# Rescheduling of the output projection's evictions, x loads, early transposes and side splits

A Trainium2 kernel in raw Bass, reviewed for correctness before it was run.

## The reference

~~~python
import jax, jax.numpy as jnp
from jax import lax
import numpy as np
D_MODEL = 2048
BATCH = 1
SEQ = 512
DEPTH = 1
GRID_W = 64
PLE_DIM = 256
HG_HEADS = 8
HG_DK = 128
HG_DV = 128
HG_W = HG_HEADS * HG_DK
HG_CHUNK = 64
NA_HEADS = 8
NA_HD = 128
NA_W = NA_HEADS * NA_HD
NA_KH = 8
NA_KW = 16
N_IN = 5 * HG_W + 4 * NA_W + 2 * D_MODEL
EPS = 1e-6
NEG = -1e30
F_MIN = 1e-6
kernel_name = "hybrid_hgrn2_natten_gated_encoder"
_SPLITS = [HG_W, 2 * HG_W, 3 * HG_W, 4 * HG_W, 5 * HG_W,
           5 * HG_W + NA_W, 5 * HG_W + 2 * NA_W, 5 * HG_W + 3 * NA_W,
           5 * HG_W + 4 * NA_W, 5 * HG_W + 4 * NA_W + D_MODEL]
def _rms(x, g):
    xf = x.astype(jnp.float32)
    y = xf * lax.rsqrt(jnp.mean(xf * xf, axis=-1, keepdims=True) + EPS)
    return (y * g.astype(jnp.float32)).astype(x.dtype)
def _gla_scan(q, k, v, logf):
    B, S, H, dk = q.shape
    C = HG_CHUNK
    n = S // C
    def to_chunks(a):
        return a.astype(jnp.float32).reshape(B, n, C, H, a.shape[-1]).transpose(1, 0, 3, 2, 4)
    qc, kc, vc, gc = to_chunks(q), to_chunks(k), to_chunks(v), to_chunks(logf)
    tri = jnp.tril(jnp.ones((C, C), dtype=bool))
    def step(state, xs):
        qb, kb, vb, gb = xs
        b = jnp.cumsum(gb, axis=-2)
        o_inter = jnp.einsum('bhtk,bhkv->bhtv', qb * jnp.exp(b), state)
        diff = b[:, :, :, None, :] - b[:, :, None, :, :]
        decay = jnp.exp(jnp.where(tri[:, :, None], diff, NEG))
        att = jnp.einsum('bhtk,bhsk,bhtsk->bhts', qb, kb, decay)
        o_intra = jnp.einsum('bhts,bhsv->bhtv', att, vb)
        b_last = b[:, :, -1:, :]
        new_state = state * jnp.exp(b_last[:, :, 0, :, None]) + jnp.einsum(
            'bhsk,bhsv->bhkv', kb * jnp.exp(b_last - b), vb)
        return new_state, o_inter + o_intra
    s0 = jnp.zeros((B, H, dk, v.shape[-1]), jnp.float32)
    _, out = lax.scan(step, s0, (qc, kc, vc, gc))
    return out.transpose(1, 0, 3, 2, 4).reshape(B, S, H, v.shape[-1])
def _hgrn2_bidir(q_raw, i_raw, z_fwd, z_bwd, lb_fwd, lb_bwd):
    B, S, _ = q_raw.shape
    q = jax.nn.silu(q_raw).reshape(B, S, HG_HEADS, HG_DK)
    v = i_raw.reshape(B, S, HG_HEADS, HG_DV)
    def gates(z, lb):
        z = z.astype(jnp.float32).reshape(B, S, HG_HEADS, HG_DK)
        lb = lb.reshape(HG_HEADS, HG_DK)
        f = lb + (1.0 - lb) * jax.nn.sigmoid(z)
        logf = jnp.log(jnp.maximum(f, F_MIN))
        k = (1.0 - lb) * jax.nn.sigmoid(-z)
        return k, logf
    kf, gf = gates(z_fwd, lb_fwd)
    kb, gb = gates(z_bwd, lb_bwd)
    o_f = _gla_scan(q, kf, v, gf)
    rev = lambda a: jnp.flip(a, axis=1)
    o_b = rev(_gla_scan(rev(q), rev(kb), rev(v), rev(gb)))
    return o_f + o_b
def _neighbourhood_attention(q, k, v, rpb):
    B, S, H, hd = q.shape
    rows = S // GRID_W
    kh = min(NA_KH, rows)
    kw = NA_KW
    r = jnp.arange(rows)
    r_start = jnp.clip(r - kh // 2, 0, rows - kh)
    ridx = r_start[:, None] + jnp.arange(kh)[None, :]
    c = jnp.arange(GRID_W)
    c_start = jnp.clip(c - kw // 2, 0, GRID_W - kw)
    col_in = (c[None, :] >= c_start[:, None]) & (c[None, :] < c_start[:, None] + kw)
    qg = q.reshape(B, rows, GRID_W, H, hd)
    kg = k.reshape(B, rows, GRID_W, H, hd)[:, ridx]
    vg = v.reshape(B, rows, GRID_W, H, hd)[:, ridx]
    s = jnp.einsum('brqhd,brakhd->brhqak', qg, kg).astype(jnp.float32) * (hd ** -0.5)
    row_off = ridx - r[:, None] + (NA_KH - 1)
    col_off = jnp.clip(c[None, :] - c[:, None] + (NA_KW - 1), 0, 2 * NA_KW - 2)
    bias = rpb.astype(jnp.float32)[:, row_off[:, None, :, None], col_off[None, :, None, :]]
    bias = bias.transpose(1, 0, 2, 3, 4)
    s = jnp.where(col_in[None, None, None, :, None, :], s + bias[None], NEG)
    pr = jax.nn.softmax(s.reshape(B, rows, H, GRID_W, kh * GRID_W), axis=-1).reshape(s.shape)
    o = jnp.einsum('brhqak,brakhd->brqhd', pr.astype(v.dtype), vg)
    return o.reshape(B, S, H * hd)
def setup_inputs(seed: int = 0) -> dict:
    key = jax.random.key(seed)
    ks = jax.random.split(key, 16)
    n = jax.random.normal
    f32 = jnp.float32
    return {
        "x": n(ks[0], (BATCH, SEQ, D_MODEL), f32),
        "p": n(ks[1], (DEPTH, BATCH, SEQ, PLE_DIM), f32),
        "norm_g": 1.0 + 0.02 * n(ks[2], (DEPTH, D_MODEL), f32),
        "w_in": n(ks[3], (DEPTH, D_MODEL, N_IN), f32) * D_MODEL ** -0.5,
        "hgrn_lb": n(ks[4], (DEPTH, 2, HG_W), f32),
        "hgrn_onorm": 1.0 + 0.02 * n(ks[5], (DEPTH, HG_DV), f32),
        "na_qnorm": 1.0 + 0.02 * n(ks[6], (DEPTH, NA_HD), f32),
        "na_knorm": 1.0 + 0.02 * n(ks[7], (DEPTH, NA_HD), f32),
        "na_rpb": 0.02 * n(ks[8], (DEPTH, NA_HEADS, 2 * NA_KH - 1, 2 * NA_KW - 1), f32),
        "w_branch_a": n(ks[9], (DEPTH, HG_W, D_MODEL), f32) * HG_W ** -0.5,
        "w_branch_b": n(ks[10], (DEPTH, NA_W, D_MODEL), f32) * NA_W ** -0.5,
        "w_out": n(ks[11], (DEPTH, D_MODEL, D_MODEL), f32) * D_MODEL ** -0.5,
        "ple_norm": 1.0 + 0.02 * n(ks[12], (DEPTH, D_MODEL), f32),
        "w_ple_gate": n(ks[13], (DEPTH, D_MODEL, D_MODEL), f32) * D_MODEL ** -0.5,
        "w_ple": n(ks[14], (DEPTH, PLE_DIM, D_MODEL), f32) * PLE_DIM ** -0.5,
    }
def reference(x, p, norm_g, w_in, hgrn_lb, hgrn_onorm, na_qnorm, na_knorm, na_rpb,
              w_branch_a, w_branch_b, w_out, ple_norm, w_ple_gate, w_ple):
    B, S, _ = x.shape
    lbp = jax.nn.softmax(hgrn_lb.astype(jnp.float32), axis=0)
    lower = jnp.cumsum(lbp, axis=0) - lbp[0:1]
    for i in range(DEPTH):
        h = _rms(x, norm_g[i])
        u = h @ w_in[i]
        (hq, hi, hf_fwd, hf_bwd, hgate, nq, nk, nv, ngate, m_a, m_b) = jnp.split(u, _SPLITS, axis=-1)
        oa = _hgrn2_bidir(hq, hi, hf_fwd, hf_bwd, lower[i, 0], lower[i, 1])
        oa = _rms(oa, hgrn_onorm[i]).reshape(B, S, HG_W).astype(x.dtype)
        ya = (oa * jax.nn.silu(hgate)) @ w_branch_a[i]
        q = _rms(nq.reshape(B, S, NA_HEADS, NA_HD), na_qnorm[i])
        k = _rms(nk.reshape(B, S, NA_HEADS, NA_HD), na_knorm[i])
        v = nv.reshape(B, S, NA_HEADS, NA_HD)
        ob = _neighbourhood_attention(q, k, v, na_rpb[i])
        yb = (ob * jax.nn.silu(ngate)) @ w_branch_b[i]
        y = jax.nn.sigmoid(m_a) * ya + jax.nn.sigmoid(m_b) * yb
        x = x + y @ w_out[i]
        g = jax.nn.sigmoid(_rms(x, ple_norm[i]) @ w_ple_gate[i])
        x = x + (p[i] @ w_ple[i]) * g
    return x
_drawn_inputs = setup_inputs
def setup_inputs(seed=0):
    import zlib
    import numpy as np
    out = dict(_drawn_inputs(seed))
    spreads = {}
    factors = {'norm_g': 6.518,
     'hgrn_onorm': 24.705,
     'na_qnorm': 8.0,
     'na_knorm': 8.0,
     'na_rpb': 100.382,
     'ple_norm': 200.0,
     'w_ple_gate': 31.584,
     'p': 6.245,
     'w_ple': 6.248}
    for name, (base, spread) in spreads.items():
        noise = np.random.default_rng([zlib.crc32(name.encode()), seed]).standard_normal(out[name].shape)
        drawn = base * np.exp(spread * noise) if base else spread * noise
        out[name] = __import__('jax').numpy.asarray(drawn.astype(out[name].dtype))
    for name, factor in factors.items():
        out[name] = (out[name] * factor).astype(out[name].dtype)
    return out
~~~

## The kernel before

This version passed the check below.

Parts that the change does not touch are left out, as marked.

~~~python
from contextlib import ExitStack
import concourse.bass as bass
from concourse import mybir
ALU = mybir.AluOpType
ACT = mybir.ActivationFunctionType
F32 = mybir.dt.float32
F32R = mybir.dt.float32r
U32 = mybir.dt.uint32
AX = mybir.AxisListType
P = 128
RING = 3
AHEAD = 2
GRID_W, KH, KW = 64, 8, 16
CHUNK = 128
LEVELS = (64, 32, 16, 8)
BASE = 8
NL = len(LEVELS) + 2
EPS, F_MIN, NEG = 1e-6, 1e-6, -1e30
HQ, HF, HB, HI, HG, NQ, NK, NV, NG = range(9)
def build_kernel(nc, x, p, norm_g, w_in, hgrn_lb, hgrn_onorm, na_qnorm, na_knorm, na_rpb,
                 w_branch_a, w_branch_b, w_out, ple_norm, w_ple_gate, w_ple, out):
    S, D = x.shape[1], x.shape[2]
    HW = w_branch_a.shape[1]
    H = HW // P
    PLE = p.shape[3]
    NT, KT, PT = S // P, D // P, PLE // P
    NR, NC = 2 * KH - 1, 2 * KW - 1
    ROWS = S // GRID_W
    assert S == 512 and D == 2048 and H == 8 and ROWS == KH and PT == 2
    SCALE = float(P) ** -0.5
    QC, KC = GRID_W // NT, 2 * KW
    KEY_COL = [min(max(QC * t - KW // 2, 0), GRID_W - KC) for t in range(NT)]
    V_COL = sorted({c + b * (KC // 2) for c in KEY_COL for b in range(2)})
    KIND = [0, 1, 1, 2]
    PITCH = 2 * KC
    COL = [0, 2 * HW, 3 * HW, HW, 4 * HW, 5 * HW, 6 * HW, 7 * HW, 8 * HW]
    MA, MB = 9 * HW, 9 * HW + D
    TILES = [HQ, HF, HB, HG, NQ, NK, NG]
    TA = {j: n + 1 for n, j in enumerate(TILES)}
    NJ, NU = len(TILES), 2 * len(TILES)
    STEPS = 18
    STEP_UNIT = {i: n for n, i in enumerate(i for i in range(STEPS) if i not in (8, 10, 14, 16))}
    SPLIT_AT = {i - (i in (9, 11, 15, 17)): n for i, n in STEP_UNIT.items()}
    U_MERGE = H * NU
    U_BRANCH = U_MERGE + 8
    U_OUT = U_BRANCH + 2 * KT
    PLAIN = 8
    BLOCKS = [(m, n) for m in range(2) for n in range(4, KT, 2)]
    LOOPS = len(BLOCKS) // 3
    P_ROWS = PLAIN + 7 * len(BLOCKS)
    GROUPS = 2
    P_ALL = P_ROWS + 28 * GROUPS
    OUT_GROUPS, OUT_STEPS = 2, 28
    U_PLE = U_OUT + OUT_STEPS * OUT_GROUPS
    PLE_UNITS, PLE_PW = 9, 6
    TURN_EARLY = 6
    DREAD = {HQ: 1, HG: 2, NQ: 3, NK: 4, NG: 5}
# ... lines 58 to 67 left out
    z_dram = nc.dram_tensor("z_dram", [2 * H, P, S], F32, kind="Internal").ap()
    val_dram = [nc.dram_tensor(n, [S, HW], F32, kind="Internal").ap() for n in ("val_dram", "nv_dram")]
    gate_dram = nc.dram_tensor("gate_dram", [2, KT, P, S], F32, kind="Internal").ap()
    rpb_dram = nc.dram_tensor("rpb_dram", [H, QC * NR * PITCH], F32, kind="Internal").ap()
    with ExitStack() as ctx:
        ctx.enter_context(nc.allow_non_contiguous_dma(reason="norm weights, one element per partition"))
        def sb(name, shape, dt=F32, where=ctx):
            return where.enter_context(nc.sbuf_tensor(name, shape, dt))
        def sem(name):
            return ctx.enter_context(nc.semaphore(name))
# ... lines 78 to 102 left out
        mm_ps = ctx.enter_context(nc.psum_tensor("mm_ps", [P, 3, 512], F32))
        ax_ps = ctx.enter_context(nc.psum_tensor("ax_ps", [P, 5, 512], F32))
# ... lines 105 to 235 left out
        p_landed, p_turned, p_hi_done, p_lo_done = (sem(n) for n in ("p_landed", "p_turned", "p_hi_done", "p_lo_done"))
        pn_in, x2_turned, h2_hi, h2_lo, x2_sq, ss_sum = (
            sem(n) for n in ("pn_in", "x2_turned", "h2_hi", "h2_lo", "x2_sq", "ss_sum"))
        rstd_root, rstd_ready, pw_ready = (sem(n) for n in ("rstd_root", "rstd_ready", "pw_ready"))
        g_ready, gp_ready, res_ready, out_stored = (sem(n) for n in ("g_ready", "gp_ready", "res_ready", "out_stored"))
        ORDER = (len(LEVELS), NL - 1, *range(len(LEVELS)))
        START_SPLIT, START_ROOT = {0: 0, 8: 1, 24: 2}, {4: 2, 12: 3}
        MS_BANK = (2, 0, 1)
        POOL_STEPS = 20 + 3 * (len(LEVELS) - 1)
        block = ctx.enter_context(nc.Block())
        class Units:
# ... lines 247 to 252 left out
            def loads(self, i):
                return self.num(i) - (OUT_STEPS * OUT_GROUPS if self.first + i >= U_PLE else 0)
            def raw_slot(self, i):
                return self.loads(i) % RING
# ... lines 257 to 270 left out
        def split_hi(act, us, i):
# ... lines 272 to 275 left out
            else:
                act.wait_ge(unit_done, us.num(i) - (RING - 1))
            nc.scalar.activation(w_hi[:, s, :], w_raw[:, r, :], ACT.Copy).then_inc(hi_done, 1)
        def split_lo(dve, us, i):
# ... lines 280 to 283 left out
            else:
                dve.wait_ge(unit_done, us.num(i) - (RING - 1))
            nc.vector.tensor_tensor(w_lo[:, s, :], w_raw[:, r, :],
                                    w_hi[:, s, :].bitcast(F32), ALU.subtract).then_inc(lo_done, 1)
        def acts(i, j):
            return tuple(a[:, 8 * j:8 * j + 8, i * (S // 2):(i + 1) * (S // 2)] for a in (act_hi, act_lo))
        P_SIDE = [(0, 0), (0, 1), 1, 2, (1, 1), 3, 4]
        S_COUNT = {3: 1, 2: 2, 1: 3, 4: 4}
        P_QUARTER = [0, 1, 0, 0, 1, 2, 3]
        Q_DONE = [4, 4, 5, 6]
        T_COUNT = {2: 1, 3: 2, 4: 3, 5: 4}
# ... lines 295 to 316 left out
        ROW_SIDE = [(0, 0), (0, 1), 1, 2, (1, 1), 3, 4]
        ROW_PAIR = {0: 0, 1: 1, 2: 2, 3: 3, 5: 0, 6: 1, 4: 3}
        ROW_AT = {row_unit(j): j for j in range(28)}
        ROW_SUMS = {**{8 + n: n + 1 for n in range(8)}, **{(18, 19, 22, 23)[n]: 9 + n for n in range(4)}, **{24 + n: 13 + n for n in range(4)}}
# ... lines 321 to 327 left out
        STREAM_UNIT = {row_stream(j): j for j in range(28) if row_unit(j)[0]}
# ... lines 329 to 369 left out
                                    q_hi[:, i % RING, :].bitcast(F32), ALU.subtract).then_inc(qlo_done, 1)
        def feature(n):
            return n // 2 + 8 * (n % 2)
        LATE_TILES = {1: (6, 7), 2: (8, 9, 10, 11), 3: (12, 13), 4: (14, 15)}
        O_PAIR = {0: 0, 1: 1, 2: 2, 3: 3, 6: 1, 5: 0, 4: 3}
        SY_AT = {2: 1, 3: 2, 6: 3, 5: 4}
        def o_bank(u, t):
            n = 2 * O_PAIR[u] + t
            return mm_ps[:, n, :] if n < 3 else ax_ps[:, n - 3, :]
        def pieces(ap):
            return ap.rearrange("p (a b) -> p a b", b=S // 2)
        def x2_block(g, t, j):
            if g == 0:
# ... lines 383 to 402 left out
        def h2_bank(k):
            if k < TURN_EARLY:
                return ax_ps[:, 1 + k % 2, :]
            return ax_ps[:, 1 + (k - TURN_EARLY + 2) % 4, :]
        def o_wait_raw(eng, g, j):
            slot, n = row_load(GROUPS + g, j)[:2]
            eng.wait_ge(r_ready[slot], 16 * n)
        def o_hi(act, g, j):
            num = U_OUT + OUT_STEPS * g + j
            if j in ROW_SUMS:
                act.wait_ge(o_sum, 16 * g + ROW_SUMS[j])
            else:
                o_wait_raw(act, g, j)
            act.wait_ge(unit_done, num - 2)
            nc.scalar.activation(w_hi[:, num % RING, :], o_slots[row_slot(j)], ACT.Copy).then_inc(hi_done, 1)
        def o_lo(dve, g, j):
            num = U_OUT + OUT_STEPS * g + j
            dve.wait_ge(hi_done, num + 1)
            dve.wait_ge(unit_done, num - 2)
            nc.vector.tensor_tensor(w_lo[:, num % RING, :], o_slots[row_slot(j)],
                                    w_hi[:, num % RING, :].bitcast(F32), ALU.subtract).then_inc(lo_done, 1)
# ... lines 424 to 437 left out
        ST = [dict(q=slice(CHUNK, S), k=slice(0, S - CHUNK)), dict(q=slice(0, S - CHUNK), k=slice(CHUNK, S))]
        FEED = [[0, 1, 2], [3, 2, 1]]
# ... lines 440 to 452 left out
        def acc_full(eng, us, c, t):
            if t < NT - 1:
                eng.wait_ge(acc_done, c * (NT - 1) + (t + 1))
            else:
                eng.wait_ge(unit_done, us.num(PLE_UNITS))
        def branch_of(i):
            return (i % 2, i // 2) if i < 4 else (i // 2, i % 2)
# ... lines 460 to 474 left out
        def _(sp):
# ... lines 476 to 614 left out
            def o_fetch(g, j):
                slot, n, kh, nh, kp = row_load(g, j)
                first = U_OUT + OUT_STEPS * g
                if g == 0 and slot in (0, 1):
                    sp.wait_ge(y_ready, KT - 1 + slot)
                elif g == 0 and j in (3, 5, 7):
                    sp.wait_ge(lo_done, U_OUT - 2 + (j - 3) // 2)
                elif g == 0 and j < 8:
                    sp.wait_ge(zb_ready, H)
# ... lines 624 to 626 left out
                else:
                    n_ = row_stream(j) - 4
                    o = STREAM_UNIT[n_ % 24]
                    base, sums = (first, 16 * g) if n_ >= 0 else (first - OUT_STEPS, 16 * g - 16)
                    if o < 8:
                        sp.wait_ge(lo_done, base + o + 1)
# ... lines 633 to 639 left out
                sp.dma_start(dst, wo_v[:, k0:k0 + 2, c:c + 512]).then_inc(r_ready[slot], 16)
            for g in range(OUT_GROUPS):
                for j in range(OUT_STEPS):
                    o_fetch(g, j)
                    if g == 0 and j == 3:
                        bring_gates(sp, KT - 1)
                    if g == 0 and j == 9:
                        sp.dma_start(pn_c[:, :], pn_v).then_inc(pn_in, 16)
            def ple_load(us, i, c):
                cols_ = slice(c * 512, (c + 1) * 512)
                k = ple_k(i)
                load_w(sp, us, i, wp_v[:, :, cols_] if i == PLE_PW else wg_v[:, k:k + 2, cols_])
            def store_out(c):
                for t in range(NT):
# ... lines 654 to 664 left out
        def _(pool):
# ... lines 666 to 725 left out
            def key_sides(h, d):
                pool.wait_ge(key_ready, 2 * h + (d + 1))
                for n, l in enumerate(ORDER):
                    pool.wait_ge(dec_ready, 12 * h + (6 * d + n + 1))
                    if l < len(LEVELS):
# ... lines 731 to 736 left out
            def head(h):
# ... lines 738 to 743 left out
                for kind in range(3):
                    d = (KIND.index(kind) * QC - KEY_COL[KIND.index(kind)])
                    v = bias[:, :, KW - d:KW - d + KC].rearrange("p a j -> p j a")
                    w = m_win[:, kind, :].rearrange("p (j a) -> p j a", a=1).to_broadcast([P, KC, KH])
                    nc.gpsimd.tensor_tensor(bias_w[:, kind], v, w, ALU.add).then_inc(bias_ready, 1)
            head(0)
            for h in range(1, H):
                head(h)
            pool.wait_ge(za_stored, 16 * (H - 1))
            pool.wait_ge(za_part, H)
            for q in range(H):
                if q == 2:
                    pool.wait_ge(normed, 3 * H)
                    pool.dma_start(z_dram[H - 1], z_a[:, :]).then_inc(za_last, 16)
                if q == 3:
# ... lines 759 to 765 left out
                    pool.wait_ge(zb_last, 16)
                if q >= 2:
                    pool.wait_ge(z_lo_done, 2 * (q - 1))
                pool.dma_start(back[:, q % 2], z_dram[2 * q:2 * q + 2].rearrange("f p s -> p f s")).then_inc(z_in[q % 2], 16)
            pool.wait_ge(sy_lo_done, 2)
            for t in range(NT):
                pool.dma_start(x2a[:, t, :], x_v[:, t, 0:1024]).then_inc(xo_in[t], 16)
            pool.wait_ge(sy_lo_done, 4)
            pool.wait_ge(o_ev, 6)
            for t in range(NT):
                k = 4 * (t % 2)
                pool.dma_start(act_x[:, t // 2, k:k + 4, S // 2:S],
                               x_v[:, t, 1024:2048].rearrange("p (a b) -> p a b", b=S // 2)).then_inc(xo_in[t], 16)
            pool.wait_ge(unit_done, U_OUT + OUT_STEPS + 24)
            pool.dma_start(p_in[:, :, :], p_v).then_inc(p_landed, 16)
        @block.scalar
        def _(act):
            A = nc.scalar.activation
# ... lines 784 to 806 left out
            def plain_gate(g):
# ... lines 808 to 810 left out
                A(g_out[:, g % 2, :], plain_bank(g), ACT.Sigmoid).then_inc(g_out_ready, 1)
            def sum_hi(n, t, done):
                act.wait_ge(s_sum, done)
                A(s_hl[:, n - 1, :, 0], t[:, :, :], ACT.Copy).then_inc(s_hi_done, 1)
            plain_hi(act, 3)
# ... lines 816 to 914 left out
            def tile(h, j):
                n = NJ * h + TILES.index(j)
                ps = mm_ps[:, n % 3, :]
                act.wait_ge(unit_done, 2 * n + 2)
                if j in (HF, HB):
                    A(logf[:, :], ps, ACT.Sigmoid)
# ... lines 921 to 984 left out
            for h in range(1, H):
                head(h)
            def merge_gate(n, b, slot, done):
                act.wait_ge(unit_done, done)
                A(g_ab[:, slot, b, :], mm_ps[:, b, :], ACT.Sigmoid).then_inc(gate_ready, 1)
            def z_hi_tiles(k0, k1):
# ... lines 991 to 1023 left out
            def sy_hi(n):
                act.wait_ge(unit_done, U_OUT)
                act.wait_ge(sy_sum, 32)
                A(sy_hl[:, n - 1, :, 0], sy_source(n), ACT.Copy).then_inc(sy_hi_done, 1)
            def o_copy(g):
                act.wait_ge(unit_done, U_OUT + OUT_STEPS * g + 7)
                if g == 0:
                    act.wait_ge(a_lo_done, KT)
                    act.wait_ge(sy_sum, 32)
                else:
                    act.wait_ge(o_ev, 22 * g - 2)
                for t in range(2):
                    A(o_u[t], o_bank(0, t), ACT.Copy).then_inc(o_p1, 1)
            def token_squares(g, n):
                t, j = n // 2, n % 2
                num = 8 * g + n
                act.wait_ge(o_ev, 22 * g + 22)
                if num:
                    act.wait_ge(x2_sq, num)
                A(pieces(junk[:, :]), x2_block(g, t, j), ACT.Square, accum_out=ssq[:, 2 * g + j, t:t + 1]).then_inc(x2_sq, 1)
            def h2_hi_tile(k):
                act.wait_ge(x2_turned, k + 1)
                if k == 0:
                    act.wait_ge(pn_in, 16)
                if k == 8:
                    act.wait_ge(unit_done, U_PLE)
                A(h2_tile(0, k), pieces(h2_bank(k)), ACT.Copy, scale=pn_c[:, k:k + 1]).then_inc(h2_hi, 1)
            for g in range(OUT_GROUPS):
                for j in range(2 if g == 0 else 0, OUT_STEPS):
                    o_hi(act, g, j)
                    if g == 0 and j in (3, 4, 6, 8):
                        sy_hi({3: 1, 4: 2, 6: 4, 8: 3}[j])
                    if g == 0 and j == 3:
                        y_hi(KT - 1)
                    if j == 10:
                        o_copy(g)
                    if g == 1 and 4 <= j < 12:
                        token_squares(0, j - 4)
                    if g == 1 and 20 <= j < 20 + TURN_EARLY:
                        h2_hi_tile(j - 20)
            def p_hi_tile(k):
                act.wait_ge(p_turned, k + 1)
                A(p_hi[:, k, :], ax_ps[:, 1 + k, :], ACT.Copy).then_inc(p_hi_done, 1)
            for i in range(AHEAD):
                split_hi(act, Units(U_PLE), i)
            for c in range(4):
                us = Units(U_PLE + PLE_UNITS * c)
                for i in range(PLE_UNITS):
                    if c < 3 or i + AHEAD < PLE_UNITS:
                        split_hi(act, us, i + AHEAD)
                    if c == 0 and i == 1:
                        for k in range(PT):
                            p_hi_tile(k)
                    if c == 0 and i in LATE_TILES:
                        for k in LATE_TILES[i]:
                            h2_hi_tile(k)
                    if c == 0 and 4 <= i < 8:
                        token_squares(1, 2 * i - 8)
                        token_squares(1, 2 * i - 7)
                    if c == 0 and i == 8:
                        act.wait_ge(ss_sum, 3)
# ... lines 1085 to 1092 left out
        def _(dve):
            TT, STT, TS = nc.vector.tensor_tensor, nc.vector.scalar_tensor_tensor, nc.vector.tensor_scalar
# ... lines 1095 to 1112 left out
            HALF = {n: v.bitcast(F32) for (i, j) in ((0, 0), (0, 1), (1, 0), (1, 1))
                    for n, v in zip((f"hi{i}{j}", f"lo{i}{j}"), acts(i, j))}
            def half_sum(n, o, a, b, op):
                if n:
                    dve.wait_ge(s_sum, n)
                TT(o, a, b, op).then_inc(s_sum, 1)
            def sum_lo(n, t, done):
                dve.wait_ge(s_hi_done, done)
                TT(s_hl[:, n - 1, :, 1], t, s_hl[:, n - 1, :, 0].bitcast(F32), ALU.subtract).then_inc(s_lo_done, 1)
            v1, v2 = t1[:, :, :], t2[:, :, :]
# ... lines 1123 to 1148 left out
            def evict(r, b, u):
                done = r * 21 + 7 * b
                dve.wait_ge(p_unit, p_num(r, b, u) + 1)
                c = c_out[:, b % 3]
# ... lines 1153 to 1158 left out
                if u == 3:
                    TT(u_2[:, :], p_bank(3), p_1[:, :], ALU.add).then_inc(p_evict, 1)
                    dve.wait_ge(p_evict, done + 2)
                    TT(u_4[:, :], p_bank(2), u_2[:, :], ALU.add).then_inc(p_evict, 1)
                if u == 5:
                    TT(u_3[:, :], p_bank(5), u_2[:, :], ALU.add).then_inc(p_evict, 1)
                    dve.wait_ge(p_evict, done + 4)
                    TT(c[:, 1, hi], p_bank(2), u_3[:, :], ALU.add).then_inc(p_evict, 1)
                    TT(c[:, 0, hi], p_bank(4), u_3[:, :], ALU.add).then_inc(p_evict, 1)
                if u == 6:
                    dve.wait_ge(p_evict, done + 3)
                    TT(c[:, 1, lo], p_bank(6), u_4[:, :], ALU.add).then_inc(p_evict, 1)
            def pre_blocks(r, is_first=False):
# ... lines 1172 to 1204 left out
            def row_evict(g, n):
                last = P_ROWS + 28 * g
                done = 14 * g
                for t in range(2):
                    if n == 0:
# ... lines 1210 to 1220 left out
                    elif n == 2:
                        dve.wait_ge(r_evict, done + 3 + t)
                        TT(r_u[:, 1, t, :], row_bank(2, t), r_u[:, 0, t, :], ALU.add).then_inc(r_evict, 1)
                    elif n == 3:
                        dve.wait_ge(p_unit, last + 23)
                        dve.wait_ge(r_evict, done + 5 + t)
                        if g:
                            dve.wait_ge(r_stored[1], 32 * g)
                        TT(r_c[:, 1, t, :], row_bank(6, t), r_u[:, 1, t, :], ALU.add).then_inc(r_evict, 1)
                    elif n == 4:
                        dve.wait_ge(p_unit, last + 24)
                        dve.wait_ge(r_evict, done + 5 + t)
                        TT(r_u[:, 0, t, :], row_bank(5, t), r_u[:, 0, t, :], ALU.add).then_inc(r_evict, 1)
                    elif n == 5:
                        dve.wait_ge(r_evict, done + 9 + t)
                        dve.wait_ge(r_stored[0], (16, 64)[g])
                        TT(r_c[:, 0, t, :], row_bank(2, t), r_u[:, 0, t, :], ALU.add).then_inc(r_evict, 1)
# ... lines 1238 to 1269 left out
            def forget_gate(h, d):
# ... lines 1271 to 1274 left out
                dve.wait_ge(forget, 4 * h + (2 * d + 1))
                TS(logf[:, :], logf[:, :], F_MIN, None, ALU.max).then_inc(forget, 1)
            def chain(h, d, first=0):
                if first == 0:
# ... lines 1279 to 1303 left out
                for n in range(first, first + 2):
                    query_side(n)
                    if n + 2 < NL:
                        distance(n + 2)
            def place(h, d, bank, mask, written, done):
                dve.wait_ge(pool_step, POOL_STEPS)
                written()
                o, s = (v.rearrange("p (t u) -> p t u", t=NT) for v in (att[:, d, :], ax_ps[:, bank, :]))
                k = mask.bitcast(U32).rearrange("p (a u) -> p a u", a=1).to_broadcast([P, NT, CHUNK])
                nc.vector.copy_predicated(o, k, s).then_inc(done, 1)
            def base_products(h, d):
                def written():
# ... lines 1316 to 1362 left out
            def tile(h, j):
                n = NJ * h + TILES.index(j)
                ps = mm_ps[:, n % 3, :]
                dve.wait_ge(unit_done, 2 * n + 2)
                dve.wait_ge(tile_act, NJ * h + TA[j])
                if j in (NQ, NK):
# ... lines 1369 to 1376 left out
            def late(i, g):
# ... lines 1378 to 1380 left out
                if 1 <= i <= 4:
# ... lines 1382 to 1389 left out
                    dve.wait_ge(s_biased, 4 * g + (t + 1))
                    nc.vector.tensor_reduce(soft[:, 0, t:t + 1], prob[:, t % 2, :], AX.X, ALU.max).then_inc(s_max, 1)
                    dve.wait_ge(s_max, 4 * g + (t + 1))
                    TS(soft[:, 1, t:t + 1], soft[:, 0, t:t + 1], -1.0, None, ALU.mult).then_inc(s_neg, 1)
# ... lines 1394 to 1460 left out
            def merge_y(n):
# ... lines 1462 to 1466 left out
                for b in range(2):
                    dve.wait_ge(unit_done, U_BRANCH + branch_unit(n, b) + 1)
                    TT(g_ab[:, slot, b, :], branch_ps(slot, b), g_ab[:, slot, b, :], ALU.mult).then_inc(y_part, 1)
                dve.wait_ge(y_part, 2 * n + 2)
# ... lines 1471 to 1502 left out
            for i in range(2 * KT):
# ... lines 1504 to 1517 left out
                if i >= 4 and i % 2 == 0:
                    merge_y(i // 2 - 1)
                    if i // 2 - 1 & 1:
                        y_sums(i // 4 - 1)
            def sy_lo(n, done):
                dve.wait_ge(sy_hi_done, done)
                TT(sy_hl[:, n - 1, :, 1], sy_source(n), sy_hl[:, n - 1, :, 0].bitcast(F32), ALU.subtract).then_inc(sy_lo_done, 1)
            def o_weight_sum(g, j):
# ... lines 1526 to 1529 left out
                if u == 5:
                    o, x, y = row_slot(j), row_slot(j), row_load(g, j)[0]
                else:
                    o, x, y = row_slot(j), row_load(g, j)[0], row_slot(j)
                TT(o_slots[o], o_slots[x], o_slots[y], ALU.subtract).then_inc(o_sum, 1)
            def o_evict(g, n):
                first, done = U_OUT + OUT_STEPS * g, 22 * g
                brought = 16 * (g + 1)
                for t in range(2):
                    u = pieces(o_u[t])
                    x11, x12 = x2_block(g, t, 0), x2_block(g, t, 1)
                    x21, x22 = x2_block(g, t + 2, 0), x2_block(g, t + 2, 1)
                    if n == 0:
                        dve.wait_ge(unit_done, first + 8)
                        dve.wait_ge(xo_in[t], brought)
                        o, x, y = x11, x11, pieces(o_bank(1, t))
                    elif n == 1:
                        dve.wait_ge(o_p1, 2 * g + t + 1)
                        dve.wait_ge(o_ev, done + 1 + t)
                        o, x, y = x11, x11, u
                    elif n == 2:
                        dve.wait_ge(unit_done, first + 14)
                        dve.wait_ge(xo_in[t + 2], brought)
                        o, x, y = x22, x22, pieces(o_bank(2, t))
                    elif n == 3:
                        o, x, y = x12, x12, pieces(o_bank(2, t))
                    elif n == 4:
                        dve.wait_ge(unit_done, first + 16)
                        dve.wait_ge(o_ev, done + 3 + t)
                        o, x, y = u, pieces(o_bank(3, t)), u
                    elif n == 5:
                        dve.wait_ge(o_ev, done + 9 + t)
                        o, x, y = x12, x12, u
                    elif n == 6:
                        dve.wait_ge(unit_done, first + 22)
                        dve.wait_ge(o_ev, done + 11 + t)
                        o, x, y = x12, x12, pieces(o_bank(6, t))
                    elif n == 7:
                        dve.wait_ge(unit_done, first + 24)
                        dve.wait_ge(o_ev, done + 11 + t)
                        o, x, y = u, pieces(o_bank(5, t)), u
                    elif n == 8:
                        dve.wait_ge(o_ev, done + 15 + t)
                        o, x, y = x22, x22, u
                    elif n == 9:
                        dve.wait_ge(o_ev, done + 15 + t)
                        o, x, y = x21, x21, u
                    else:
                        dve.wait_ge(unit_done, first + 28)
                        dve.wait_ge(o_ev, done + 19 + t)
                        o, x, y = x21, x21, pieces(o_bank(4, t))
                    TT(o, x, y, ALU.add).then_inc(o_ev, 1)
            def h2_lo_tile(k):
                dve.wait_ge(h2_hi, k + 1)
                STT(h2_tile(1, k), pieces(h2_bank(k)), pn_c[:, k:k + 1], h2_tile(0, k).bitcast(F32),
                    ALU.mult, ALU.subtract).then_inc(h2_lo, 1)
            for g in range(OUT_GROUPS):
                for j in range(2 if g == 0 else 0, OUT_STEPS):
                    o_lo(dve, g, j)
                    if g == 0 and j == 2:
                        merge_y(KT - 1)
                        y_sums(7)
                    if g == 0 and j in (4, 6, 9, 12):
                        sy_lo({4: 1, 6: 2, 9: 4, 12: 3}[j], {4: 1, 6: 2, 9: 3, 12: 4}[j])
                    if g == 0 and j == 4:
                        y_lo(KT - 1)
                    for n, at in enumerate((13, 14, 16, 17, 18, 22, 24, 26, 27)):
                        if j == at:
                            o_evict(g, n)
                    if g and j in (1, 2):
                        o_evict(g - 1, 8 + j)
                    if j + 2 in ROW_SUMS:
                        o_weight_sum(g, j + 2)
                    if g == 1 and 21 <= j < 21 + TURN_EARLY:
                        h2_lo_tile(j - 21)
            def p_lo_tile(k):
                dve.wait_ge(p_hi_done, k + 1)
                TT(p_lo[:, k, :], ax_ps[:, 1 + k, :], p_hi[:, k, :].bitcast(F32), ALU.subtract).then_inc(p_lo_done, 1)
            def token_sums():
                dve.wait_ge(x2_sq, 16)
                TT(stat[:, 3, :], ssq[:, 0, :], ssq[:, 1, :], ALU.add).then_inc(ss_sum, 1)
                for n in (2, 3):
                    dve.wait_ge(ss_sum, n - 1)
                    TT(stat[:, 3, :], stat[:, 3, :], ssq[:, n, :], ALU.add).then_inc(ss_sum, 1)
            split_lo(dve, Units(U_PLE), 0)
            o_evict(1, 9)
            o_evict(1, 10)
            split_lo(dve, Units(U_PLE), 1)
            for c in range(4):
                us = Units(U_PLE + PLE_UNITS * c)
                for i in range(PLE_UNITS):
                    if c < 3 or i + AHEAD < PLE_UNITS:
# ... lines 1622 to 1625 left out
                    if c == 0 and i in LATE_TILES:
                        for k in LATE_TILES[i]:
                            h2_lo_tile(k)
                    if i == PLE_PW + 1:
                        if c:
                            dve.wait_ge(res_ready, 4 * c)
                        for t in range(NT):
                            dve.wait_ge(unit_done, us.num(PLE_PW + 1))
                            nc.vector.tensor_copy(p_w[:, t, :], ax_ps[:, 1 + t, :]).then_inc(pw_ready, 1)
                    if c == 0 and i == 7:
# ... lines 1636 to 1648 left out
        def _(pe):
            MM = nc.tensor.matmul
# ... lines 1651 to 1687 left out
            FREED = {1: 1, 2: 5, 3: 2, 4: 6, 5: 4, 6: 7}
# ... lines 1689 to 1710 left out
            def columns(us, i, bank, k0, kn, start, stop, m_hi, m_lo, split=None):
                pe.wait_ge(lo_done, us.num(i) + 1)
                s = us.slot(i)
                for k in range(kn):
# ... lines 1715 to 1719 left out
                    mm = MM(bank, wl, m_hi[:, k0 + k, :], start=False, stop=stop and k == kn - 1)
                mm.then_inc(unit_done, 1)
            def tile_free(n):
                if n < 3:
# ... lines 1724 to 1793 left out
            def outputs(h):
                pe.wait_ge(att_ready, h + 1)
                pe.wait_ge(state_ready, 6 * h + 6)
                for t in range(NT):
# ... lines 1798 to 1801 left out
                    if t < NT - 1:
                        terms.append((state[:, 1, NT - 2 - t, :], st_q[:, 1, c]))
                    for n, (lhs, rhs) in enumerate(terms):
                        mm = MM(ax_ps[:, 4, c], lhs, rhs, start=n == 0, stop=n == len(terms) - 1)
                mm.then_inc(o_done, 1)
# ... lines 1807 to 1810 left out
            def late(i, g):
# ... lines 1812 to 1832 left out
                if 3 <= i <= 6:
# ... lines 1834 to 1839 left out
                    for k in range(2):
                        mm = MM(ax_ps[:, 4, t * P:(t + 1) * P], n_v[:, V_COL.index(KEY_COL[t] + k * (KC // 2)), :], prob_t[:, t % 2, k * P:(k + 1) * P],
                                start=k == 0, stop=k == 1)
                    mm.then_inc(pv_done, 1)
# ... lines 1844 to 1914 left out
            def rows(us, i, terms, last, rounds=1):
                pe.wait_ge(lo_done, us.num(i) + 1)
                s = us.slot(i)
                for t in [n + NT * r for r in range(rounds) for n in range(NT)]:
# ... lines 1919 to 1922 left out
                        mm = MM(o, a_h, wl, start=False, stop=stop)
                    if last is not None and t < NT - 1:
                        mm.then_inc(last, 1)
                mm.then_inc(unit_done, 1)
            def turn_x2(k):
                if k < 2:
                    pe.wait_ge(o_ev, 30)
                elif k < TURN_EARLY:
                    pe.wait_ge(h2_lo, k - 1)
                elif k < 8:
                    pe.wait_ge(o_ev, 44)
                elif k < 10:
                    pe.wait_ge(p_lo_done, PT)
                else:
                    pe.wait_ge(h2_lo, k - 3)
                for t in range(NT):
                    mm = nc.tensor.transpose(h2_bank(k)[:, t * P:(t + 1) * P], x2_cols(k, t), ident[:, :])
                mm.then_inc(x2_turned, 1)
            def out_group(g):
                for j in range(OUT_STEPS):
                    u, kp = row_unit(j)
                    num = U_OUT + OUT_STEPS * g + j
                    if kp == 0 and g == 0:
                        if u == 0:
                            pe.wait_ge(gate_ready, 4)
                        if 1 <= u <= 2:
                            pe.wait_ge(y_part, 2 * (KT - 2 + u))
                    elif kp == 0 and u < 4:
                        pe.wait_ge(o_ev, 22 * (g - 1) + (16, 14, 8, 22)[u])
                    if kp == 0 and u == 5:
                        pe.wait_ge(o_p1, 2 * g + 2)
                    if kp == 0 and u in (4, 6):
                        pe.wait_ge(o_ev, 22 * g + {6: 2, 4: 10}[u])
                    if kp == 0 and g == 0 and u in SY_AT:
                        pe.wait_ge(sy_lo_done, SY_AT[u])
                    pe.wait_ge(lo_done, num + 1)
                    for t in range(2):
                        tok = slice(t * P, (t + 1) * P)
                        for k in range(2):
# ... lines 1962 to 1969 left out
                                m = p_side(u, kk)
                            o = o_bank(u, t)
                            MM(o, m[:, 0, tok], wh, start=kp == 0 and k == 0, stop=False)
                            MM(o, m[:, 1, tok], wh, start=False, stop=False)
                            mm = MM(o, m[:, 0, tok], wl, start=False, stop=kp == 3 and k == 1)
                    mm.then_inc(unit_done, 1)
                    if g == 1 and 17 <= j < 17 + TURN_EARLY:
                        turn_x2(j - 17)
            for g in range(OUT_GROUPS):
                out_group(g)
            def turn_p():
                pe.wait_ge(p_landed, 16)
                pe.wait_ge(h2_lo, TURN_EARLY)
                for k in range(PT):
                    for t in range(NT):
                        mm = nc.tensor.transpose(ax_ps[:, 1 + k, t * P:(t + 1) * P], p_in[:, t, k * P:(k + 1) * P], ident[:, :])
                    mm.then_inc(p_turned, 1)
            for c in range(4):
                us = Units(U_PLE + PLE_UNITS * c)
                for i in range(PLE_UNITS):
                    def terms(t):
                        tok = slice(t * P, (t + 1) * P)
                        if i == PLE_PW:
                            if c:
                                pe.wait_ge(pw_ready, 4 * c + (t - 3))
                            elif t == 0:
                                pe.wait_ge(h2_lo, KT)
                            for k in range(PT):
                                yield k, p_hi[:, k, tok], p_lo[:, k, tok], ax_ps[:, 1 + t, :], k == 0, k == PT - 1
                            return
                        if i == 0:
                            if c:
                                pe.wait_ge(g_ready, 4 * c + (t - 3))
                            elif t < 2:
                                pe.wait_ge(o_ev, 38)
                        for w in range(2):
                            k = ple_k(i) + w
                            if c == 0 and t == 0:
                                pe.wait_ge(h2_lo, max(k + 1, TURN_EARLY))
                            yield w, h2_tok(0, k, t), h2_tok(1, k, t), acc(t), k == 0, k == KT - 1
                    rows(us, i, terms, acc_done if i == PLE_UNITS - 1 else None)
                    if c == 0 and i == 0:
                        turn_p()
                    if c == 0 and i + 1 in LATE_TILES:
                        for k in LATE_TILES[i + 1]:
                            turn_x2(k)
INPUTS = ["x", "p", "norm_g", "w_in", "hgrn_lb", "hgrn_onorm", "na_qnorm", "na_knorm", "na_rpb",
          "w_branch_a", "w_branch_b", "w_out", "ple_norm", "w_ple_gate", "w_ple"]
def kernel(**inputs):
# ... lines 2019 to 2023 left out
    for name in INPUTS:
        a = np.ascontiguousarray(inputs[name])
        arrays[f"in_{name}"] = a
        args.append(nc.dram_tensor(f"in_{name}", a.shape, mybir.dt.from_np(a.dtype), kind="ExternalInput").ap())
    shape = np.asarray(inputs["x"]).shape
    args.append(nc.dram_tensor("out_0", shape, F32, kind="ExternalOutput").ap())
# ... lines 2030 to 2033 left out
~~~

## The change

The change smooths the two output-projection groups. In group 0, evictions of product 2 move to the start of group 1, and every count on `o_ev` except the group totals 22 and 44 is now derived from an order table through `ev(g, n, t)`. Loads of x are paced by `unit_done`, and the PLE norm weights are fetched earlier from the Pool queue. The six early transposes of x2 are spread over more steps of group 1, with their high and low splits following two steps later.

~~~diff
--- before.py
+++ after.py
@@ -372,8 +372,14 @@
             return n // 2 + 8 * (n % 2)
         LATE_TILES = {1: (6, 7), 2: (8, 9, 10, 11), 3: (12, 13), 4: (14, 15)}
         O_PAIR = {0: 0, 1: 1, 2: 2, 3: 3, 6: 1, 5: 0, 4: 3}
         SY_AT = {2: 1, 3: 2, 6: 3, 5: 4}
+        O_ORDER = ((0, 1, 4, 5, 6, 7, 2, 3, 8, 9, 10), tuple(range(11)))
+        O_AT = ({14: 0, 22: 1, 23: 4, 24: 5, 25: 6, 26: 7}, {13: 0, 14: 1, 16: 2, 17: 3, 18: 4, 22: 5, 24: 6, 26: 7, 27: 8})
+        O_AFTER = {1: 2, 2: 3, 3: 8, 4: 9, 5: 10}
+        TURN_AT = {17: 0, 18: 1, 21: 2, 22: 3, 25: 4, 26: 5}
+        def ev(g, n, t=1):
+            return 22 * g + 2 * O_ORDER[g].index(n) + t + 1
         def o_bank(u, t):
             n = 2 * O_PAIR[u] + t
             return mm_ps[:, n, :] if n < 3 else ax_ps[:, n - 3, :]
         def pieces(ap):
@@ -642,10 +648,8 @@
                 for j in range(OUT_STEPS):
                     o_fetch(g, j)
                     if g == 0 and j == 3:
                         bring_gates(sp, KT - 1)
-                    if g == 0 and j == 9:
-                        sp.dma_start(pn_c[:, :], pn_v).then_inc(pn_in, 16)
             def ple_load(us, i, c):
                 cols_ = slice(c * 512, (c + 1) * 512)
                 k = ple_k(i)
                 load_w(sp, us, i, wp_v[:, :, cols_] if i == PLE_PW else wg_v[:, k:k + 2, cols_])
@@ -748,8 +752,9 @@
                     nc.gpsimd.tensor_tensor(bias_w[:, kind], v, w, ALU.add).then_inc(bias_ready, 1)
             head(0)
             for h in range(1, H):
                 head(h)
+            pool.dma_start(pn_c[:, :], pn_v).then_inc(pn_in, 16)
             pool.wait_ge(za_stored, 16 * (H - 1))
             pool.wait_ge(za_part, H)
             for q in range(H):
                 if q == 2:
@@ -768,13 +773,15 @@
                     pool.wait_ge(z_lo_done, 2 * (q - 1))
                 pool.dma_start(back[:, q % 2], z_dram[2 * q:2 * q + 2].rearrange("f p s -> p f s")).then_inc(z_in[q % 2], 16)
             pool.wait_ge(sy_lo_done, 2)
             for t in range(NT):
+                pool.wait_ge(unit_done, U_OUT + 4 + 2 * t)
                 pool.dma_start(x2a[:, t, :], x_v[:, t, 0:1024]).then_inc(xo_in[t], 16)
             pool.wait_ge(sy_lo_done, 4)
-            pool.wait_ge(o_ev, 6)
+            pool.wait_ge(o_ev, ev(0, 2))
             for t in range(NT):
                 k = 4 * (t % 2)
+                pool.wait_ge(unit_done, U_OUT + OUT_STEPS + 1 + 2 * t)
                 pool.dma_start(act_x[:, t // 2, k:k + 4, S // 2:S],
                                x_v[:, t, 1024:2048].rearrange("p (a b) -> p a b", b=S // 2)).then_inc(xo_in[t], 16)
             pool.wait_ge(unit_done, U_OUT + OUT_STEPS + 24)
             pool.dma_start(p_in[:, :, :], p_v).then_inc(p_landed, 16)
@@ -1030,9 +1037,9 @@
                 if g == 0:
                     act.wait_ge(a_lo_done, KT)
                     act.wait_ge(sy_sum, 32)
                 else:
-                    act.wait_ge(o_ev, 22 * g - 2)
+                    act.wait_ge(o_ev, ev(g - 1, 9))
                 for t in range(2):
                     A(o_u[t], o_bank(0, t), ACT.Copy).then_inc(o_p1, 1)
             def token_squares(g, n):
                 t, j = n // 2, n % 2
@@ -1056,17 +1063,19 @@
                     if g == 0 and j == 3:
                         y_hi(KT - 1)
                     if j == 10:
                         o_copy(g)
-                    if g == 1 and 4 <= j < 12:
-                        token_squares(0, j - 4)
-                    if g == 1 and 20 <= j < 20 + TURN_EARLY:
-                        h2_hi_tile(j - 20)
+                    if g == 1 and 8 <= j < 16:
+                        token_squares(0, j - 8)
+                    if g == 1 and j - 2 in TURN_AT:
+                        h2_hi_tile(TURN_AT[j - 2])
             def p_hi_tile(k):
                 act.wait_ge(p_turned, k + 1)
                 A(p_hi[:, k, :], ax_ps[:, 1 + k, :], ACT.Copy).then_inc(p_hi_done, 1)
             for i in range(AHEAD):
                 split_hi(act, Units(U_PLE), i)
+                if i == 0:
+                    h2_hi_tile(TURN_EARLY - 1)
             for c in range(4):
                 us = Units(U_PLE + PLE_UNITS * c)
                 for i in range(PLE_UNITS):
                     if c < 3 or i + AHEAD < PLE_UNITS:
@@ -1532,9 +1541,9 @@
                 else:
                     o, x, y = row_slot(j), row_load(g, j)[0], row_slot(j)
                 TT(o_slots[o], o_slots[x], o_slots[y], ALU.subtract).then_inc(o_sum, 1)
             def o_evict(g, n):
-                first, done = U_OUT + OUT_STEPS * g, 22 * g
+                first = U_OUT + OUT_STEPS * g
                 brought = 16 * (g + 1)
                 for t in range(2):
                     u = pieces(o_u[t])
                     x11, x12 = x2_block(g, t, 0), x2_block(g, t, 1)
@@ -1544,40 +1553,43 @@
                         dve.wait_ge(xo_in[t], brought)
                         o, x, y = x11, x11, pieces(o_bank(1, t))
                     elif n == 1:
                         dve.wait_ge(o_p1, 2 * g + t + 1)
-                        dve.wait_ge(o_ev, done + 1 + t)
+                        dve.wait_ge(o_ev, ev(g, 0, t))
                         o, x, y = x11, x11, u
                     elif n == 2:
                         dve.wait_ge(unit_done, first + 14)
                         dve.wait_ge(xo_in[t + 2], brought)
                         o, x, y = x22, x22, pieces(o_bank(2, t))
                     elif n == 3:
+                        if g == 0:
+                            dve.wait_ge(o_ev, ev(g, 6, t))
                         o, x, y = x12, x12, pieces(o_bank(2, t))
                     elif n == 4:
                         dve.wait_ge(unit_done, first + 16)
-                        dve.wait_ge(o_ev, done + 3 + t)
+                        dve.wait_ge(o_ev, ev(g, 1, t))
                         o, x, y = u, pieces(o_bank(3, t)), u
                     elif n == 5:
-                        dve.wait_ge(o_ev, done + 9 + t)
+                        dve.wait_ge(o_ev, ev(g, 4, t))
                         o, x, y = x12, x12, u
                     elif n == 6:
                         dve.wait_ge(unit_done, first + 22)
-                        dve.wait_ge(o_ev, done + 11 + t)
+                        dve.wait_ge(o_ev, ev(g, 5, t))
                         o, x, y = x12, x12, pieces(o_bank(6, t))
                     elif n == 7:
                         dve.wait_ge(unit_done, first + 24)
-                        dve.wait_ge(o_ev, done + 11 + t)
+                        dve.wait_ge(o_ev, ev(g, 5, t))
                         o, x, y = u, pieces(o_bank(5, t)), u
                     elif n == 8:
-                        dve.wait_ge(o_ev, done + 15 + t)
+                        dve.wait_ge(o_ev, ev(g, 7, t))
+                        dve.wait_ge(o_ev, ev(g, 2, t))
                         o, x, y = x22, x22, u
                     elif n == 9:
-                        dve.wait_ge(o_ev, done + 15 + t)
+                        dve.wait_ge(o_ev, ev(g, 7, t))
                         o, x, y = x21, x21, u
                     else:
                         dve.wait_ge(unit_done, first + 28)
-                        dve.wait_ge(o_ev, done + 19 + t)
+                        dve.wait_ge(o_ev, ev(g, 9, t))
                         o, x, y = x21, x21, pieces(o_bank(4, t))
                     TT(o, x, y, ALU.add).then_inc(o_ev, 1)
             def h2_lo_tile(k):
                 dve.wait_ge(h2_hi, k + 1)
@@ -1588,21 +1600,20 @@
                     o_lo(dve, g, j)
                     if g == 0 and j == 2:
                         merge_y(KT - 1)
                         y_sums(7)
-                    if g == 0 and j in (4, 6, 9, 12):
-                        sy_lo({4: 1, 6: 2, 9: 4, 12: 3}[j], {4: 1, 6: 2, 9: 3, 12: 4}[j])
-                    if g == 0 and j == 4:
+                    if g == 0 and j in (5, 7, 11, 15):
+                        sy_lo({5: 1, 7: 2, 11: 4, 15: 3}[j], {5: 1, 7: 2, 11: 3, 15: 4}[j])
+                    if g == 0 and j == 6:
                         y_lo(KT - 1)
-                    for n, at in enumerate((13, 14, 16, 17, 18, 22, 24, 26, 27)):
-                        if j == at:
-                            o_evict(g, n)
-                    if g and j in (1, 2):
-                        o_evict(g - 1, 8 + j)
+                    if j in O_AT[g]:
+                        o_evict(g, O_AT[g][j])
+                    if g and j in O_AFTER:
+                        o_evict(g - 1, O_AFTER[j])
                     if j + 2 in ROW_SUMS:
                         o_weight_sum(g, j + 2)
-                    if g == 1 and 21 <= j < 21 + TURN_EARLY:
-                        h2_lo_tile(j - 21)
+                    if g == 1 and j - 2 in TURN_AT:
+                        h2_lo_tile(TURN_AT[j - 2])
             def p_lo_tile(k):
                 dve.wait_ge(p_hi_done, k + 1)
                 TT(p_lo[:, k, :], ax_ps[:, 1 + k, :], p_hi[:, k, :].bitcast(F32), ALU.subtract).then_inc(p_lo_done, 1)
             def token_sums():
@@ -1611,8 +1622,9 @@
                 for n in (2, 3):
                     dve.wait_ge(ss_sum, n - 1)
                     TT(stat[:, 3, :], stat[:, 3, :], ssq[:, n, :], ALU.add).then_inc(ss_sum, 1)
             split_lo(dve, Units(U_PLE), 0)
+            h2_lo_tile(TURN_EARLY - 1)
             o_evict(1, 9)
             o_evict(1, 10)
             split_lo(dve, Units(U_PLE), 1)
             for c in range(4):
@@ -1925,9 +1937,9 @@
                         mm.then_inc(last, 1)
                 mm.then_inc(unit_done, 1)
             def turn_x2(k):
                 if k < 2:
-                    pe.wait_ge(o_ev, 30)
+                    pe.wait_ge(o_ev, ev(1, 3))
                 elif k < TURN_EARLY:
                     pe.wait_ge(h2_lo, k - 1)
                 elif k < 8:
                     pe.wait_ge(o_ev, 44)
@@ -1947,13 +1959,13 @@
                             pe.wait_ge(gate_ready, 4)
                         if 1 <= u <= 2:
                             pe.wait_ge(y_part, 2 * (KT - 2 + u))
                     elif kp == 0 and u < 4:
-                        pe.wait_ge(o_ev, 22 * (g - 1) + (16, 14, 8, 22)[u])
+                        pe.wait_ge(o_ev, ev(g - 1, (7, 6, 3, 10)[u]))
                     if kp == 0 and u == 5:
                         pe.wait_ge(o_p1, 2 * g + 2)
                     if kp == 0 and u in (4, 6):
-                        pe.wait_ge(o_ev, 22 * g + {6: 2, 4: 10}[u])
+                        pe.wait_ge(o_ev, ev(g, {6: 0, 4: 4}[u]))
                     if kp == 0 and g == 0 and u in SY_AT:
                         pe.wait_ge(sy_lo_done, SY_AT[u])
                     pe.wait_ge(lo_done, num + 1)
                     for t in range(2):
@@ -1972,10 +1984,10 @@
                             MM(o, m[:, 0, tok], wh, start=kp == 0 and k == 0, stop=False)
                             MM(o, m[:, 1, tok], wh, start=False, stop=False)
                             mm = MM(o, m[:, 0, tok], wl, start=False, stop=kp == 3 and k == 1)
                     mm.then_inc(unit_done, 1)
-                    if g == 1 and 17 <= j < 17 + TURN_EARLY:
-                        turn_x2(j - 17)
+                    if g == 1 and j in TURN_AT:
+                        turn_x2(TURN_AT[j])
             for g in range(OUT_GROUPS):
                 out_group(g)
             def turn_p():
                 pe.wait_ge(p_landed, 16)
@@ -2000,13 +2012,13 @@
                         if i == 0:
                             if c:
                                 pe.wait_ge(g_ready, 4 * c + (t - 3))
                             elif t < 2:
-                                pe.wait_ge(o_ev, 38)
+                                pe.wait_ge(o_ev, ev(1, 7))
                         for w in range(2):
                             k = ple_k(i) + w
                             if c == 0 and t == 0:
-                                pe.wait_ge(h2_lo, max(k + 1, TURN_EARLY))
+                                pe.wait_ge(h2_lo, k + 1)
                             yield w, h2_tok(0, k, t), h2_tok(1, k, t), acc(t), k == 0, k == KT - 1
                     rows(us, i, terms, acc_done if i == PLE_UNITS - 1 else None)
                     if c == 0 and i == 0:
                         turn_p()
~~~

## The check

The check is the build for the chip, then a run in the instruction-level simulator with its race detector on. The run must end, and the outputs must be finite and agree with the reference within bounds. The ways it can end:

A. it passes
B. a data race: two accesses to the same memory (SBUF, PSUM or DRAM) that nothing orders, a PSUM bank conflict among them
C. a semaphore race: a wait that different increments can meet, or an increment or clear that is not ordered with a wait and can change what the wait sees
D. deadlock or hang: instructions wait on each other for ever, whether the build finds the cycle, the simulator stops, or the run times out
E. NaN or inf turns up in an output or on the way
F. wrong values: finite, but they differ from the reference by more than the check allows
G. a read of memory that was never written or still holds another tile's data, or an access out of bounds
H. the build refuses the kernel: no space, an operand or instruction that the hardware rules do not allow, or a check of the builder such as low-precision accumulation
I. the chip stops the program with an error

## The review, before the run

**Eviction order against `ev`.** `O_AT[0]` gives 0, 1, 4, 5, 6, 7 at steps 14 and 22–26. `O_AFTER` gives 2, 3, 8, 9, 10 at steps 1–5 of group 1. That is exactly `O_ORDER[0]`. Group 1 runs 0..8, then 9 and 10 in the tail, in natural order. Each eviction adds 2, so the totals stay 22 and 44, and the untouched waits on 22 and 44 keep their meaning.

**Same-engine dependencies in the new order.**
- `u`: 1 reads it, 4 rewrites it after `ev(g, 1, t)`, 5 reads it, 7 rewrites it after `ev(g, 5, t)`, and 8 and 9 read it after `ev(g, 7, t)`.
- x12 in group 0: 5, 6, then 3. Eviction 3 now waits `ev(g, 6, t)`. In group 1, eviction 3 comes first and 5's wait covers it.
- x22: 8 additionally waits `ev(g, 2, t)`, 13+t in group 0, later than 7's 11+t.
- x21 is first touched by 9, after eviction 2 has waited for `xo_in[t + 2]`.

**PSUM banks.**
- Group 1's units 0–3 wait for evictions 7, 6, 3 and 10 of group 0, at counts 12, 10, 16 and 22. These are the last readers of the four pairs.
- Product 2 stays in ax 1 and 2 until step 2 of group 1. Its next writer is step 8, held at 16.
- Units 6 and 4 wait for evictions 0 and 4: 2 and 6 in group 0, 24 and 32 in group 1.
- `o_copy(1)` waits 20, the last read of `o_u`.
- `turn_x2(0)` and `turn_x2(1)` wait 30, the end of reads from ax 1 and 2.

**`xo_in` reuse.** A second load must not satisfy a wait for 16. Pool waits `ev(0, 2)` = 14, after all four first waits have passed. The loads then need at most `U_OUT + 35`, six steps before DVE asks for 32 at step 13. PE reaches that count without those loads.

**Sides.** `sy_lo` runs at 5, 7, 11 and 15 in order 1, 2, 4, 3. PE wants counts 1–4 at steps 8, 10, 16 and 18. `o_lo` at step 15 only needs unit 12 finished, so no cycle forms. `y_lo(KT - 1)` at step 6 needs unit 3 finished. Feature 15 is inferred to be consumed at step 7, from `feature` and the eviction counts; `row_unit` is not shown.

**Early transposes.** PE turns after steps 17, 18, 21, 22, 25 and 26. ACT and DVE follow at 19, 20, 23, 24 and 27, with tile 5 after their first PLE split.
- DVE at 19 waits for PE step 17, whose low half DVE made at 17. The same gap holds at 20, 23, 24 and 27.
- `turn_x2(4)` needs `h2_lo` 3, from DVE step 23. `turn_x2(5)` needs 4, from step 24.
- Tile 5 needs PE step 26 and nothing later, so the tail closes. ACT and DVE both count tiles in order.
- No turn comes earlier in PE order than before, so the memory under `h2_tile` is at least as free.

**Relaxed wait.** `h2_lo, k + 1` still covers the tiles each row reads. The reuse of ax 1 and 2 is guarded separately in `turn_p` by `pe.wait_ge(h2_lo, TURN_EARLY)`.

**`token_squares(0, ·)`** at steps 8–15 waits 22, reached at DVE step 5. DVE needs nothing later from ACT to get there.

**Least trusted.** `pool.dma_start(pn_c[:, :], pn_v)` now runs right after the Pool head loop, with no wait, while head 7 may still be in flight elsewhere. It is safe if `pn_c` has its own storage, which is likely for one small column per feature tile but not shown. Its readers are ordered: ACT waits `pn_in`, and DVE waits `h2_hi`. Hidden waits in `o_fetch` on the moved split counts are a smaller worry.

**Numerics.** Only the order of fp32 adds into x12 in group 0 changes.

Chances: A 86%, B 5%, C 1%, D 4%, E 0.5%, F 1.5%, G 1%, H 0.7%, I 0.3%.

Forecast: A

## The result

The version passed the check. It also gave the right result on a Trainium2 chip.

## Which parts matter

Each of these was run through the same check:

- the change without its part at lines 772 to 1069 (from `pool.dma_start(x2a[:, t, :], x_v[:, t, 0:1024]).then_inc(xo_in[t], 16)`) of the kernel before: failed with a semaphore race ("SemaphoreRace: DVE (I-7025) waits for semaphore $230 xo_in2 >= 16, which can be met by Pool (I-1373) (incremented it to 16) and also by Pool (I-1379) (incremented it to 32): on hardware the wait may pass after either.")
- the change without its part at lines 1536 to 1561 (from `first, done = U_OUT + OUT_STEPS * g, 22 * g`) of the kernel before: deadlocked ("DeadlockException: Deadlock detected! / simulate(): machine quiescent with 42 timeline(s) still parked — deadlock: /   core 0 I-1381: parked on SemWait { wait: SyncWait { sync_type: semaphore, id: 234, ant_name: Some("o_ev"), wait_mode: sem_ge_imm, wait_value: Some(14), wait_reg: None }, receive_overhead_ns: 8 }")

## Why

The change holds chiefly because the counts on `o_ev` that the new order alters were moved with it; the literal 22 and 44 still name the group totals. `ev(g, n, t)` returns the value that eviction n reaches in `O_ORDER[g]`, and `O_AT` and `O_AFTER` issue the evictions in that order, with 9 and 10 of group 1 called after the loop. Group 0 runs 0, 1, 4, 5, 6, 7 and then 2, 3, 8, 9, 10 inside group 1.

**Waits inside DVE.** In group 0, eviction 5 is now the fourth, at step 24. Evictions 0, 1 and 4 come before it and give a count of 6. The new `dve.wait_ge(o_ev, ev(g, 4, t))` asks for 5 and 6. The old `done + 9 + t` asks for 9 and 10. Counts 7 and 8 come from eviction 5 itself and 9 from eviction 6, all behind that wait on the same engine.

The run with the old lines 1536 to 1561 deadlocked. The printed timeline is parked on `o_ev` at 14. That fits Pool's `ev(0, 2)`, later than the point where the count stops. That DVE stands at eviction 5 is read from the code, since the other 41 parked timelines are not printed.

**Reuse of `xo_in`.** Each of these semaphores goes to 16 for the first load of x and to 32 for the second. Eviction 2 of group 0 waits for 16 on `xo_in[t + 2]`. In the old order, a count of 6 on `o_ev` meant that eviction 2 was over. In the new order, 6 means evictions 0, 1 and 4, and eviction 2 ends at 14, which is what `pool.wait_ge(o_ev, ev(0, 2))` asks for.

With the part at 772 to 1069 left out, the simulator reported that DVE's wait for 16 on `xo_in2` could be met at 16 or at 32. That part also held the new `unit_done` wait before each second load. For t = 2 it needs step 4 of group 1 finished on PE, so DVE's low half for step 4, which follows eviction 2 at step 1. By the code, either line would order `xo_in[2]`; the run removed both and does not separate them.

**`token_squares(0, ...)`.** It waits for 22, which group 0 now reaches at DVE step 5 of group 1. ACT starts these calls at step 8, after its high halves for steps 0 to 8. Had they stayed at step 4, ACT would wait for 22 before making high half 5. DVE needs that high half in `o_lo` at step 5, before eviction 10 brings 22. This slip was not run alone.

**PSUM.** Product 2 stays in `ax_ps` banks 1 and 2 past the end of group 0. PE's unit 2 of group 1 waits for `ev(0, 3)` = 16, the last read of those banks. The old table's 8 would stand before evictions 2 and 3, so that wait would no longer guard the banks. By the printed code the overwrite would still be held back: units 0 and 1 fill the first eight steps, so unit 2 starts no earlier than step 8, and PE's step 8 needs DVE's low half 8, which follows eviction 3 at step 2. This was not run.

**Early transposes.** Tile 5 would fall on step 28 of a 28-step loop, so `h2_hi_tile(TURN_EARLY - 1)` and `h2_lo_tile(TURN_EARLY - 1)` follow the first PLE split. Without them ACT would skip a tile; not run.

The evidence does not show the storage of `pn_c`; the pass with the race detector on is what speaks for its earlier load. Nor do the two runs test the added waits on `ev(g, 6, t)` and `ev(g, 2, t)` separately.

## On a chip

The version gave the right result on a Trainium2 chip, so for that run nothing is left open. One right run does not show that every timing is covered: the Trainium skill's DMA page says a load raises its semaphore from up to 16 engines that finish independently, so a shared `xo_in` rests on the ordering waits in the code, not on load order.

## The review in hindsight

The forecast was right. The deciding steps were matching `O_AT` and `O_AFTER` with `O_ORDER`, and the remark that "A second load must not satisfy a wait for 16", followed by `ev(0, 2)` = 14. The semaphore-race run confirms that concern.

Two points were left unsaid, though neither statement was wrong. The list of dependencies for `u` says "5 reads it" without working out eviction 5's own wait. The partial run whose deadlock the counts put there shows what a stale number does there: 6 increments stand before it, so `ev(0, 4, t)` works and `done + 9 + t` cannot.

The review also credited the `xo_in` ordering to `ev(0, 2)` alone, and treated the later `unit_done` waits only as a progress question. For t = 2 that wait orders the second load behind eviction 2 as well.

The place it trusted least, the early `pn_c` load, turned out harmless. Its caution was fair, since the allocation of `pn_c` is left out above.

## What to carry to other kernels

When work on a counting semaphore is reordered, recompute every wait on it on every engine, because an old constant may then name a different event. A constant too high for its new place can make an engine wait on its own later increments, as the deadlocked run fits. A constant too low can let a second load raise a shared semaphore before the first wait has passed, as in the race run, which had also lost the `unit_done` wait that would have ordered that load. Deriving the counts from the order table, as `ev` does, keeps the waits in step with the table; that the issue sites (`O_AT`, `O_AFTER` and the calls after the loop) follow the table, and that each wait names the right eviction, must still be checked.
